# A change to a kernel

A Trainium2 kernel in raw Bass. Each change is traced through the code before it is run; then its result is given, and at the end why.

## The inputs

From the reference program:

~~~python
D_MODEL = 1024
BATCH = 1
SEQ = 1024
DEPTH = 2
N_MIXERS = 2
PLE_DIM = 256
ROPE_THETA = 10000.0
NORM_EPS = 1e-6
Q_BLOCK = 128
MLA_HEADS = 8
MLA_Q_RANK = 256
MLA_KV_RANK = 256
MLA_NOPE_DIM = 128
MLA_ROPE_DIM = 64
MLA_V_DIM = 128
MLA_WIDTH = MLA_HEADS * MLA_V_DIM
MLA_SPLITS = [MLA_Q_RANK, MLA_Q_RANK + MLA_KV_RANK, MLA_Q_RANK + MLA_KV_RANK + MLA_ROPE_DIM]
MLA_IN = MLA_Q_RANK + MLA_KV_RANK + MLA_ROPE_DIM + MLA_WIDTH
DSA_HEADS = 8
DSA_KV_HEADS = 2
DSA_HEAD_DIM = 128
DSA_WIDTH = DSA_HEADS * DSA_HEAD_DIM
IDX_HEADS = 8
IDX_DIM = 64
TOPK_MAX = 256
DSA_SIZES = [DSA_WIDTH, DSA_KV_HEADS * DSA_HEAD_DIM, DSA_KV_HEADS * DSA_HEAD_DIM,
             IDX_HEADS * IDX_DIM, IDX_DIM, IDX_HEADS, DSA_WIDTH]
DSA_SPLITS = [int(v) for v in np.cumsum(DSA_SIZES)[:-1]]
DSA_IN = int(sum(DSA_SIZES))
N_MLA_LAYERS = (DEPTH + 1) // 2
N_DSA_LAYERS = DEPTH // 2
kernel_name = "hybrid_mla_dsa_gated_ple"
_drawn_inputs = setup_inputs
def setup_inputs(seed: int = 0) -> dict:
    key = jax.random.key(seed)
    ks = jax.random.split(key, 20)
    def w(k, shape, fan_in):
        return jax.random.normal(k, shape, jnp.float32) * (fan_in ** -0.5)
    def gain(k, shape):
        return 1.0 + 0.02 * jax.random.normal(k, shape, jnp.float32)
    x = jax.random.normal(ks[0], (BATCH, SEQ, D_MODEL), jnp.float32)
    p = jax.random.normal(ks[1], (DEPTH, BATCH, SEQ, PLE_DIM), jnp.float32)
    offset = jax.random.randint(ks[2], (BATCH, 1), 0, 1024, dtype=jnp.int32)
    positions = jnp.arange(SEQ, dtype=jnp.int32)[None, :] + offset
    return {
        "x": x,
        "p": p,
        "positions": positions,
        "norm_in": gain(ks[3], (DEPTH, D_MODEL)),
        "mla_w_in": w(ks[4], (N_MLA_LAYERS, D_MODEL, MLA_IN), D_MODEL),
        "mla_q_norm": gain(ks[5], (N_MLA_LAYERS, MLA_Q_RANK)),
        "mla_kv_norm": gain(ks[6], (N_MLA_LAYERS, MLA_KV_RANK)),
        "mla_w_uq": w(ks[7], (N_MLA_LAYERS, MLA_Q_RANK, MLA_HEADS * (MLA_NOPE_DIM + MLA_ROPE_DIM)), MLA_Q_RANK),
        "mla_w_uk": w(ks[8], (N_MLA_LAYERS, MLA_KV_RANK, MLA_HEADS, MLA_NOPE_DIM), MLA_KV_RANK),
        "mla_w_uv": w(ks[9], (N_MLA_LAYERS, MLA_KV_RANK, MLA_HEADS, MLA_V_DIM), MLA_KV_RANK),
        "mla_w_out": w(ks[10], (N_MLA_LAYERS, MLA_WIDTH, D_MODEL), MLA_WIDTH),
        "dsa_w_in": w(ks[11], (N_DSA_LAYERS, D_MODEL, DSA_IN), D_MODEL),
        "dsa_w_out": w(ks[12], (N_DSA_LAYERS, DSA_WIDTH, D_MODEL), DSA_WIDTH),
        "ple_w_proj": w(ks[13], (DEPTH, PLE_DIM, D_MODEL), PLE_DIM),
        "ple_norm": gain(ks[14], (DEPTH, D_MODEL)),
        "ple_w_gate": w(ks[15], (DEPTH, D_MODEL, D_MODEL), D_MODEL),
        "final_norm": gain(ks[16], (D_MODEL,)),
    }
def setup_inputs(seed=0):
    import zlib
    import numpy as np
    out = dict(_drawn_inputs(seed))
    spreads = {}
    factors = {'norm_in': 8.0,
     'mla_q_norm': 8.0,
     'mla_kv_norm': 8.0,
     'ple_norm': 78.048,
     'final_norm': 23.399}
    for name, (base, spread) in spreads.items():
        noise = np.random.default_rng([zlib.crc32(name.encode()), seed]).standard_normal(out[name].shape)
        drawn = base * np.exp(spread * noise) if base else spread * noise
        out[name] = __import__('jax').numpy.asarray(drawn.astype(out[name].dtype))
    for name, factor in factors.items():
        out[name] = (out[name] * factor).astype(out[name].dtype)
    return out
~~~

## The kernel

This version passes the check below. Parts that the changes do not touch are left out, as marked.

~~~python
from contextlib import ExitStack
import numpy as np
import concourse.bass as bass
from concourse import mybir
ALU = mybir.AluOpType
ACT = mybir.ActivationFunctionType
F32 = mybir.dt.float32
F32R = mybir.dt.float32r
U32 = mybir.dt.uint32
I32 = mybir.dt.int32
AX_X = mybir.AxisListType.X
P = 128
S = 1024
D = 1024
T = S // P
KD = D // P
CW = 512
HEADS = 8
RANK = 256
NOPE, ROPE_D = 128, 64
MLA_SCALE = float(np.float32((NOPE + ROPE_D) ** -0.5))
HD = 128
# ... lines 23 to 26 left out
IDX_SCALE = float(IDX_DIM ** -0.5)
# ... lines 28 to 33 left out
HALF = HD // 2
# ... lines 35 to 38 left out
ACT_TILES = [5, 6, 7]
# ... lines 40 to 44 left out
RAW_SLOTS = 3
# ... lines 46 to 53 left out
FIRST_AT = {3: 0, 4: 1, 5: 2, 6: 3, 7: 4}
# ... lines 55 to 69 left out
        ("gate", "gate1", 0, CW, 0), ("gate", "gate1", CW, CW, 1)],
}
RES = ["ring0", "ring1", "headW"]
CHUNKS = [(lay, i) + c for lay in (0, 1) for i, c in enumerate(SEQ[lay])]
# ... lines 74 to 83 stand in the diff
    steps, now = [], {n: 0 for n in DMA_SEMS + PLAIN_SEMS}
    bank_free = {b: [] for b in range(8)}
    ring_at = {"A": 0, "B": 0}
    read_by = {}
    granules = [0]
    def add(kind, incs=None, ring=None, jobs=0, freed=None, wide=False, **kw):
        s = Step()
        s.kind, s.before = kind, dict(now)
        for n, k in (incs or {}).items():
            now[n] += k * (16 if n in DMA_SEMS else 1)
        s.after = dict(now)
        s.n = dict(kw)
        s.banks, s.free = [], []
        for j in range(jobs):
            if wide:
                first = (ring_at[ring] + 1) // 2 * 2 % 4
                ring_at[ring] = first + 2
                first += 4 if ring == "B" else 0
                banks = [first, first + 1]
            else:
                banks = [ring_at[ring] % 4 + (4 if ring == "B" else 0)]
                ring_at[ring] += 1
            need = {}
            for b in banks:
                for n, v in bank_free[b]:
                    need[n] = max(need.get(n, 0), v)
            s.banks.append(banks[0])
            s.free.append(sorted(need.items()))
            for b in banks:
                bank_free[b] = [(n, s.before[n] + j + 1) for n in freed]
        steps.append(s)
        return s
    def w(chunk, d, shared=False):
        lay, i, name, src, c0, n, buf = chunk
# ... lines 118 to 120 left out
        first = (lay, i) == (0, 0)
        done = "w0" if first or shared and d % 2 else "w"
        ld = "first_ld%d" % FIRST_AT[g] if g in FIRST_AT else "raw_ld%d" % (g % RAW_SLOTS)
# ... lines 124 to 151 left out
    def split4(src, slot, ready, cols=CW, **kw):
        return add("split4", {"b_full": 1, "hi": 1, "lo": 1}, ring="B", jobs=1, freed=["lo"],
                   src=src, slot=slot, ready=ready, cols=cols, **kw)
# ... lines 155 to 157 left out
        at = [c[:2] for c in CHUNKS].index((lay, i)) + 1
# ... lines 159 to 167 left out
        bank_free[s.banks[0]] = [("xadd", now["xadd"] + m + 1)]
        wo_banks[m] = s.banks[0]
    def proj(lay, i, job, freed, incs, **kw):
        c = chunk_of(lay, i)
        half = kw.pop("half", {"z": job // 4, "kpe": job, "kiwi": job}.get(c[2]))
        kw.setdefault("m", job % 4 if c[2] == "z" else 0)
        tiles = [job] if half is None else range(4 * half, 4 * half + 4)
        if "parts" not in kw:
            kw["parts"] = None
        begun = kw.get("begun")
        s = add("proj", dict(incs, a_full=1), ring=kw.pop("ring", "A"), jobs=0 if begun is not None else 1, freed=freed,
                lay=lay, chunk=i, name=c[2], cols=c[5],
                buf=c[6], job=job, half=half, w_ready=[w_after[(lay, i, d)] for d in range(KD)],
                act=max(lo_at[("act", t)] for t in tiles), **kw)
        if begun is not None:
            s.banks, s.free = [begun], [[]]
        read_by[RES[c[6]]] = ("a_full", s.after["a_full"])
        return s
# ... lines 186 to 195 left out
    def z_chunk(lay, i, base, prefetch=True, extra=None):
        for job in range(8):
# ... lines 198 to 210 left out
    def rope_job(lay, i, job, slot, extra_inc=None, **kw):
        inc = {"rot_in": 1, "rot": 1}
        inc.update(extra_inc or {})
        return proj(lay, i, job, ["rot"], inc, slot=slot, **kw)
# ... lines 215 to 222 left out
    first = chunk_of(0, 0)
# ... lines 224 to 243 left out
        group.append(c_job(t, group=group, parts=x_parts[0], tok=first_sums))
# ... lines 245 to 247 left out
    c_job(4, ring="B", group=None, parts=x_parts[1], tok=second_sums)
# ... lines 249 to 260 left out
    fk = [key_job(0, 1, job).after["fk"] for job in range(2)]
# ... lines 262 to 268 left out
        elif k in (4, 5):
# ... lines 270 to 332 left out
    z_chunk(0, 3, CW, prefetch=False, extra=z0_extra)
# ... lines 334 to 336 left out
    def s_step(lay, h, qb, q_ready, first=False, z_done=None, mask=None):
# ... lines 338 to 341 left out
        return dict(lay=lay, ps=n % 3, qb=qb, bank=s.banks[0], nb=s.after["nb"])
# ... lines 343 to 345 left out
        jobs = qb // 4 + 1
# ... lines 347 to 357 left out
    def hproj(h, names, first=0):
# ... lines 359 to 384 left out
        lo = {}
# ... lines 386 to 414 left out
        lo[7] = t_step(0, h, order[7], *pn[7])
# ... lines 416 to 430 left out
    add_at, cut_lo, sums_at, summed = {}, {0: [], 1: []}, {}, {}
    def sq_unit(n, half):
        first = sq_n.get(half, 0) == 0
        sq_n[half] = (sq_n.get(half, 0) + 1) % KD
        slot = sq_n["slot"] % 2
# ... lines 436 to 441 left out
        sums_at[half] = s.after["tok_rs"]
# ... lines 443 to 463 left out
        group, last = [], {}
# ... lines 465 to 468 left out
        for k, (j, half, m) in enumerate(WO_JOBS):
# ... lines 470 to 505 left out
        ld = add("ph_load", {"ph_ld": 1}, half=half, reader=reader).after["ph_ld"]
# ... lines 507 to 511 left out
        ld = p_half(1, ("lo", now["lo"]))
        ph = p_cut(ld)
        ld = p_half(0, ("lo", ph))
        end = {}
        for k, (j, half, m) in enumerate(GATE_JOBS):
# ... lines 517 to 548 left out
    def tail1():
        gj = 9
        ppw, last = wo_stage(1, 7, "ple1")
# ... lines 552 to 560 left out
        n, fin = 0, None
        for j in range(2):
            for i, t in enumerate(GATE_TILES):
# ... lines 564 to 582 left out
                if j == 1:
                    if i:
                        add("store_out", {"out_st": 1}, t=GATE_TILES[i - 1], fin=fin)
                    fin = add("final", {"sq": 1, "rstd": 1, "fin": 1}, t=t, ready=q.after["xadd"],
# ... lines 587 to 595 left out
    def idx_scores(t, heads):
        keys = (t + 1) * P
        for h in heads:
            add("idx", {"b_full": 1, "relu": 1, "sc": 1}, ring=next_ring(), jobs=1, freed=["relu"],
                wide=keys > CW, t=t, h=h, keys=keys, q_ready=lo_at["kiT%d" % (t // 4)], q_ld=qi_ready[t],
                x2=now["x2_st"], gfree=read_by["G"])
    fk = [key_job(1, 0, 0, parts=cut_lo[0], gz_free=now["gr"]).after["fk"]]
# ... lines 603 to 609 stand in the diff
                          x2=now["x2_st"]).after["rot"]
    def qi_split(t, ring="B"):
        ld = "qi_ld%d" % (t % 2)
        s = add("qi_split", {"b_full": 1, "hi": 1, "lo": 1, ld: 4}, ring=ring, jobs=1, freed=["lo"], slot=t % 2, rot=rot[t])
        stack_read[t] = s.after["hi"]
        qi_ready[t] = s.after[ld]
    def kv_job(t, ring="A"):
        slot = t % 2
        rope_job(1, 2, t, slot, extra_inc={"st%d" % slot: 1, "vcopy": 1}, st_before=now["st%d" % slot], ring=ring,
                 rs=sums_at[t // 4])
# ... lines 620 to 632 left out
    fk.append(key_job(1, 0, 1, parts=cut_lo[1], gz_free=now["gr"]).after["fk"])
# ... lines 634 to 637 left out
    rots.append(key_back(1, 1, fk[1], rs=sums_at[1]).after["rot"])
# ... lines 639 to 646 left out
    for t in range(FULL + 1, T):
# ... lines 648 to 651 left out
        if t + 2 < T:
            qi_job(t + 2, next_ring())
        else:
            kv_job(t - T + 3, next_ring())
# ... lines 656 to 661 stand in the diff
            first = not now["cand"]
            st = add("bit", {"cand": 1 if first else 0, "tally": len(ACT_TILES)}, bit=bits.pop(0), first=first)
            for b in (6, 7):
                bank_free[b] = bank_free[b] + [("tally", st.after["tally"])]
            return st
# ... lines 667 to 671 left out
    for t in range(KV_EARLY, T):
        for job in range(KV_EARLY) if t == KV_EARLY else ():
            ahead(next_chunk(1, 2), job)
        ahead(next_chunk(1, 2), t)
        st = search_begin()
        kv_job(t)
# ... lines 678 to 698 stand in the diff
    k_ready, v_ready, early, p0_stored = {}, {}, [], []
    def v_prep(g, ld, act_free):
        s = add("v_split", {"hi": 1, "lo": 1}, g=g, ld=ld, act_free=act_free)
# ... lines 702 to 707 stand in the diff
            kind, incs, kw = after_bits.pop(0)
            add(kind, incs, **kw)
# ... lines 710 to 720 stand in the diff
            w(chunk_of(1, 7), k // 2 - 4)
        if k == 14:
            for qb in order[:2]:
                ps = att["n"] % 3
                early.append((0, qb, e_step(s_step(1, 0, qb, max(first_q["ready"], k_ready[0]), first=True, mask=mask_made[qb])), ps))
# ... lines 726 to 733 stand in the diff
    while after_bits:
        kind, incs, kw = after_bits.pop(0)
        add(kind, incs, **kw)
    read_by["G"] = ("found", now["found"])
    act_free = now["a_full"]
    ld = first_q["next"]
# ... lines 740 to 742 left out
        hh, g, lo = ready_pv.pop(0)
# ... lines 744 to 748 left out
        lo = t_step(1, hh, qq, pn, ps)
# ... lines 750 to 753 left out
    for h in range(HEADS):
        if h and h + 1 < HEADS:
            ld = t2_load("q", h + 1, rd)
        for i, qb in enumerate(order):
            if h == 0 and i >= 2:
                for t in MASKS[0:3] if i == 2 else [MASKS[i]]:
                    mask_made[t] = add("mask", {"mk": 1}, t=t, a_full=act_free, first=t == MASKS[0]).after["mk"]
            pv = bool(ready_pv) and i % 2 == 1
            if h or i >= 2:
# ... lines 763 to 768 stand in the diff
                    transposes()
                waiting.append((h, qb, e_step(args), ps))
            if pv and i != 3:
                outputs()
# ... lines 773 to 778 left out
            if i == 6 and h == 0:
# ... lines 780 to 782 left out
                rd = ("b_full", s.after["b_full"])
            if i == 6 and h == 1:
                rd = v_prep(1, ld2, act_free)
# ... lines 786 to 802 left out
def build(nc, x_t, in_cols, p, positions, w_in0, q_norm, kv_norm, w_uq, w_uk, w_uv, w_out0, w_in1, w_out1,
# ... lines 804 to 807 left out
    with ExitStack() as ctx:
# ... lines 809 to 811 left out
        ring = [sb("ring_hi", 2 * KD * CW, F32R), sb("ring_lo", 2 * KD * CW, F32R)]
# ... lines 813 to 820 left out
        xr = sb("xr", T * D)
        raw = sb("raw", RAW_SLOTS * CW)
        p0 = sb("p0", 1024)
        p1 = sb("p1", 1024)
        cs = sb("cs", 1024)
        t2 = sb("t2", 1024)
        gz = sb("gz", 1024)
        ident = sb("ident", P)
# ... lines 829 to 834 left out
        psum = ctx.enter_context(nc.psum_tensor("psum", [P, 8 * CW], F32))
        sem = {n: ctx.enter_context(nc.semaphore(n)) for n in DMA_SEMS + PLAIN_SEMS}
        z_dram = [nc.dram_tensor("z_scratch%d" % l, [D, S], F32, kind="Internal").ap() for l in range(2)]
        x2_dram = nc.dram_tensor("x2_scratch", [D, S], F32, kind="Internal").ap()
        q_dram = nc.dram_tensor("q_scratch", [S, D], F32, kind="Internal").ap()
        kv_dram = nc.dram_tensor("kv_scratch", [S, CW], F32, kind="Internal").ap()
# ... lines 841 to 844 left out
        rs = small[:, 16:24]
# ... lines 846 to 860 left out
        def bank(b, n=CW):
            return psum[:, b * CW:b * CW + n]
# ... lines 863 to 906 left out
        def pt_at(part, buf, kt, c0, n):
            at = PT0 + buf * 2048 + kt * 256 + c0
            return act[part][:, at:at + n]
        def pt_tiles(part, buf, qb, kt, kts):
            at = PT0 + buf * 2048 + kt * 256
# ... lines 912 to 915 left out
        def kT1(part, g, c0, n):
            at = (4 + c0 // CW) * S + g * CW + c0 % CW
            return act[part][:, at:at + n]
        def v1(part, g, c0, n):
            at = (6 + c0 // CW) * S + g * CW + c0 % CW
# ... lines 921 to 926 stand in the diff
            return (kpe, head_w)[slot][part][:, c0:c0 + n]
        def mask_at(t):
            if t < T - 1:
                return ring[0][:, KD * CW + SCORE_AT[t]:KD * CW + SCORE_AT[t + 1]]
# ... lines 931 to 976 left out
        def in4(ap):
            return ap.rearrange("p (a b) -> p a b", b=P)
# ... lines 979 to 993 left out
        def _(sp):
            for s in steps:
# ... lines 996 to 1002 left out
                    sp.dma_start(t2[:, 0:RANK], q_norm.partition_broadcast(P)).then_inc(sem["lat_ld"], 16)
                    sp.dma_start(t2[:, RANK:2 * RANK], kv_norm.partition_broadcast(P)).then_inc(sem["lat_ld"], 16)
# ... lines 1005 to 1009 left out
                    sp.wait_ge(sem["lo"], s.after["lo"])
# ... lines 1011 to 1017 left out
                    sp.wait_ge(sem["lo"], s.after["lo"])
# ... lines 1019 to 1023 left out
                                         ).then_inc(sem["qi_ld%d" % n["slot"]], 16)
                elif k == "pe_load":
                    sp.wait_ge(sem["pe_st0"], n["stored"][0])
                    sp.wait_ge(sem["pe_st1"], n["stored"][1])
                    sp.wait_ge(sem["a_full"], n["reader"])
# ... lines 1029 to 1036 left out
                    ld = sem[n["ld"]] if k == "w_first" else sem["raw_ld%d" % slot]
# ... lines 1038 to 1062 left out
                    sp.wait_ge(sem[n["reader"][0]], n["reader"][1])
                    sp.dma_start(gz[:], final_norm.partition_broadcast(P)).then_inc(sem["gain"], 16)
                elif k == "tables":
                    sp.wait_ge(sem["trig"], s.after["trig"])
                    sp.dma_start(cs_dram, cs[:]).then_inc(sem["cs_st"], 16)
                elif k == "cs_load":
                    sp.wait_ge(sem["xsum"], n["read"])
                    sp.wait_ge(sem["cs_st"], 16)
                    sp.dma_start(cs[:], cs_dram).then_inc(sem["cs_ld"], 16)
                elif k == "proj" and n["name"] == "z":
                    sp.wait_ge(sem["zs"], s.after["zs"])
                    f = n["base"] + (n["job"] % 4) * P
# ... lines 1075 to 1088 stand in the diff
                    sp.wait_ge(sem["z_st1"], n["stored"][1])
                    h = n["h"]
                    sp.dma_start(gz[:], z_dram[n["lay"]][h * P:(h + 1) * P, :]).then_inc(sem["z_ld"], 16)
                elif k == "xin":
                    sp.wait_ge(sem["b_full"], n["rows_free"])
# ... lines 1094 to 1096 left out
                        sp.wait_ge(sem["x2_st"], n["x2"])
                    src = x_t if n["lay"] == 0 else x2_dram
                    sp.dma_start(p1[:, n["slot"] * CW:(n["slot"] + 1) * CW],
                                 src[n["n"] * P:(n["n"] + 1) * P, n["half"] * CW:(n["half"] + 1) * CW]
                                 ).then_inc(sem["xin%d" % n["slot"]], 16)
                elif k == "ph_load":
                    sp.wait_ge(sem[n["reader"][0]], n["reader"][1])
                    sp.dma_start(t2[:].rearrange("p (r s) -> p r s", r=2),
                                 p[0].rearrange("(r p) s -> p r s", p=P)[:, :, n["half"] * CW:(n["half"] + 1) * CW]
                                 ).then_inc(sem["ph_ld"], 16)
                elif k == "p_load":
                    sp.wait_ge(sem[n["reader"][0]], n["reader"][1])
# ... lines 1109 to 1111 left out
                                 ).then_inc(sem["p_ld%d" % n["slot"]], 16)
                elif k == "save_x":
                    sp.wait_ge(sem["xadd"], n["ready"])
                    sp.dma_start(x2_dram[n["n"] * P:(n["n"] + 1) * P, n["half"] * CW:(n["half"] + 1) * CW],
                                 x_unit(n["n"], n["half"])).then_inc(sem["x2_st"], 16)
                elif k == "t2_load":
                    sp.wait_ge(sem[n["reader"][0]], n["reader"][1])
# ... lines 1119 to 1126 stand in the diff
                elif k == "k0_load":
                    sp.wait_ge(sem["st0"], n["stored"][0])
                    sp.wait_ge(sem["st1"], n["stored"][1])
                    sp.dma_start(p1[:].rearrange("p (t c) -> p t c", c=P),
                                 kv_dram[:, 0:P].rearrange("(t p) c -> p t c", p=P)).then_inc(sem["k0_ld"], 16)
                elif k == "store_out":
                    sp.wait_ge(sem["fin"], n["fin"])
                    t = n["t"]
                    sp.dma_start(out[t * P:(t + 1) * P, :].rearrange("p (d c) -> p d c", c=P), x_tile(t)).then_inc(sem["out_st"], 16)
            sp.wait_ge(sem["out_st"], total["out_st"])
# ... lines 1137 to 1139 left out
            def linked(ins):
                chain[0] += 1
                ins.then_inc(sem["pool_chain"], 1)
                pool.wait_ge(sem["pool_chain"], chain[0])
# ... lines 1144 to 1147 left out
                    nc.gpsimd.tensor_copy(ones_r[:], kpe[0][:, 0:P].bitcast(F32)).then_inc(sem["ones"], 1)
# ... lines 1149 to 1156 left out
                    nc.gpsimd.memset(minus_half, -0.5).then_inc(sem["consts"], 1)
                    pool.wait_ge(sem["consts"], 1)
# ... lines 1159 to 1162 left out
                        pool.wait_ge(sem[n["reader"][0]], n["reader"][1])
# ... lines 1164 to 1178 left out
                    pool.wait_ge(sem["w_hi"], s.after["w_hi"])
# ... lines 1180 to 1182 left out
                    pool.wait_ge(sem["pe_st0"], n["stored"][0])
                    pool.wait_ge(sem["pe_st1"], n["stored"][1])
                    nc.gpsimd.memset(t2[:, 0:S - P], 0.0)
                    nc.gpsimd.tensor_copy(t2[:, S - P:S], tri[:]).then_inc(sem["strip"], 1)
                elif k == "mask_first":
                    t = n["t"]
                    pool.wait_ge(sem["found"], s.before["found"])
                    nc.gpsimd.tensor_scalar(mask_first(t), score_at(t), -1.0, -NEG, ALU.add, ALU.mult).then_inc(sem["mk"], 1)
                elif k == "mask":
                    t = n["t"]
                    pool.wait_ge(sem["found"], s.before["found"])
                    if n["first"]:
                        pool.wait_ge(sem["a_full"], n["a_full"])
# ... lines 1196 to 1231 left out
        def _(act_e):
# ... lines 1233 to 1235 left out
            for s in steps:
# ... lines 1237 to 1311 left out
                elif k == "key_back" and n["lay"] == 0:
                    act_e.wait_ge(sem["b_full"], s.after["b_full"])
                    nc.scalar.activation(low_keys(n["job"]), in4(bank(s.banks[0]))[:, :, ROPE_D:2 * ROPE_D],
                                         ACT.Copy).then_inc(sem["k_low"], 1)
                elif k == "pe_split":
                    stored = "pe_st%d" % (n["t"] % 2)
                    if s.before[stored]:
                        act_e.wait_ge(sem[stored], s.before[stored])
                    act_e.wait_ge(sem["b_full"], s.after["b_full"])
                    nc.scalar.activation(turned_at(n["t"])[:, 0:CW].bitcast(F32R), bank(s.banks[0]), ACT.Copy,
                                         scale=MLA_SCALE).then_inc(sem["hi"], 1)
                elif k == "bit":
                    act_e.wait_ge(sem["cand"], s.after["cand"])
                    act_e.wait_ge(sem["lo"], s.before["lo"])
                    for t in ACT_TILES:
                        i = SEARCH.index(t)
                        if s.before["tally"] or t != ACT_TILES[0]:
                            act_e.wait_ge(sem["tally"], s.before["tally"] + ACT_TILES.index(t))
                        nc.scalar.activation(bank(6, (t + 1) * P), score_at(t), ACT.Sign,
                                             bias=u_cand.bitcast(F32)[:, i:i + 1], scale=-1.0,
                                             accum_out=cnt[:, i:i + 1]).then_inc(sem["tally"], 1)
                elif k == "sel":
                    t = n["t"]
                    i = SEARCH.index(t)
                    act_e.wait_ge(sem["thr"], 1)
                    if n["side_free"]:
                        act_e.wait_ge(sem["found"], n["side_free"])
                    nc.scalar.activation(side_at(t), score_at(t), ACT.Sign, bias=u_cand.bitcast(F32)[:, i:i + 1],
                                         scale=-1.0, accum_out=cnt[:, i:i + 1]).then_inc(sem["sgn"], 1)
                elif k == "proj":
                    name, b = n["name"], s.banks[0]
                    if name == "z":
                        slot = n["slot"]
                        at = gate_rows(s)
# ... lines 1346 to 1393 left out
                elif k == "idx":
# ... lines 1395 to 1405 left out
                    nc.scalar.activation(relu_slot(k, n["keys"]), scores_in(s.banks[0], n["keys"]), ACT.Relu,
                                         scale=IDX_SCALE).then_inc(sem["relu"], 1)
                elif k == "E":
                    ps, keys = n["ps"], (n["qb"] + 1) * P
                    act_e.wait_ge(sem["nb"], n["nb"])
                    nc.scalar.activation(rows[ps][:, 0:keys], rows[ps][:, 0:keys], ACT.Exp, bias=nb[:, ps:ps + 1],
                                         scale=-1.0,
# ... lines 1413 to 1415 left out
                        kts = min(4, n["qb"] + 1 - 4 * j)
                        split_hi(s, j, pt_tiles(0, n["pbuf"], n["qb"], 4 * j, kts), in4(bank(b, kts * P)))
                elif k == "og_split":
                    d, half = n["d"], n["half"]
# ... lines 1420 to 1425 stand in the diff
                    nc.scalar.activation(v1_all(0, n["g"]), t2[:].rearrange("p (a b) -> p a b", b=CW),
                                         ACT.Copy).then_inc(sem["hi"], 1)
        @block.vector
        def _(dve):
            chain = [0]
            def linked(ins):
                chain[0] += 1
                ins.then_inc(sem["dve_chain"], 1)
                dve.wait_ge(sem["dve_chain"], chain[0])
# ... lines 1435 to 1457 left out
            for s in steps:
# ... lines 1459 to 1475 left out
                elif k == "dg":
                    dve.wait_ge(sem["dg_hi"], s.after["dg_hi"])
                    for i, t in enumerate(dg_tiles(n["half"])):
                        last = nc.vector.scalar_tensor_tensor(dg_at(1, n["half"], i), ident[:], rs[:, t:t + 1],
                                                              dg_at(0, n["half"], i).bitcast(F32), ALU.mult, ALU.subtract)
                    last.then_inc(sem["dg_lo"], 1)
                elif k == "tab":
                    dve.wait_ge(sem["cs_ld"], n["cs"])
# ... lines 1484 to 1491 stand in the diff
                    c = n["gain"] * KD + n["d"]
                    dve.wait_ge(sem["hi"], s.after["hi"])
                    nc.vector.scalar_tensor_tensor(act_at(1, n["d"], n["half"] * CW, CW), x_unit(n["d"], n["half"]),
                                                   gcol[:, c:c + 1], act_at(0, n["d"], n["half"] * CW, CW).bitcast(F32),
                                                   ALU.mult, ALU.subtract).then_inc(sem["lo"], 1)
                elif k == "sq_unit" and not n["first"]:
                    half = n["half"]
                    dve.wait_ge(sem["xsq"], s.after["xsq"])
# ... lines 1500 to 1556 left out
                elif k == "proj":
                    name, b = n["name"], s.banks[0]
                    if name == "z":
# ... lines 1560 to 1565 left out
                        if s.before["z_st%d" % slot]:
                            dve.wait_ge(sem["z_st%d" % slot], s.before["z_st%d" % slot])
                        nc.vector.tensor_tensor(gate_rows(s), bank(b), row_half(n["half"], "row") if n["lay"] else rs_row(n["half"]),
                                                ALU.mult).then_inc(sem["zr"], 1)
                    elif name == "kpe":
                        slot = n["slot"]
                        dve.wait_ge(sem["a_full"], s.after["a_full"])
# ... lines 1573 to 1579 stand in the diff
                        if name == "qi":
                            dve.wait_ge(sem["cs_ld"], n["cs"])
                            dve.wait_ge(sem["x2_st"], n["x2"])
                            if n["stack_read"]:
                                dve.wait_ge(sem["hi"], n["stack_read"])
                            rotate(s, bank(b).rearrange("p (g u e) -> p g u e", u=2, e=32), 8, 32,
# ... lines 1586 to 1594 stand in the diff
                                   trig_tile(cos_all, job, 1, g), trig_tile(sin_all, job, 1, g),
                                   [st[:, 0:g * HD].rearrange("p (g u e) -> p g u e", u=2, e=HALF)])
                    elif name == "c":
                        dve.wait_ge(sem["rstd"], s.after["rstd"])
                        dve.wait_ge(sem["lat_ld"], 32)
# ... lines 1600 to 1775 left out
                elif k == "PV":
                    h, g = n["h"], n["g"]
                    dve.wait_ge(sem["b_full"], s.after["b_full"])
                    dve.wait_ge(sem["z_ld"], n["z_ld"])
                    dst = xr[:].rearrange("p (t c) -> p t c", c=D)[:, 2 * g:2 * g + 2, h * P:(h + 1) * P]
                    nc.vector.tensor_tensor(dst, in4(bank(s.banks[0], 256)), in4(gz[:, g * 256:(g + 1) * 256]),
                                            ALU.mult).then_inc(sem["og"], 1)
# ... lines 1783 to 1788 stand in the diff
                                            v1_all(0, n["g"]).bitcast(F32), ALU.subtract).then_inc(sem["lo"], 1)
        @block.tensor
        def _(pe):
            def product(dst, lhs, rhs, start, stop):
# ... lines 1793 to 1795 left out
            def bank_free(s, j=0):
                for name, v in s.free[j]:
                    pe.wait_ge(sem[name], v)
# ... lines 1799 to 1810 left out
            for s in steps:
# ... lines 1812 to 1843 left out
                elif k == "split4":
                    pe.wait_ge(sem[n["ready"][0]], n["ready"][1])
                    bank_free(s)
                    if n["src"] == "xr":
                        src = xr[:, n["t"] * D:n["t"] * D + CW]
                    else:
                        src = (t2 if n["src"] == "t2" else p1)[:, n["j"] * CW:(n["j"] + 1) * CW]
                    for i in range(4):
# ... lines 1852 to 1857 stand in the diff
                    for i in range(4):
                        last = nc.tensor.transpose(bank(s.banks[0])[:, i * P:(i + 1) * P],
                                                   qi_stack(n["slot"])[:, i * P:(i + 1) * P], ident[:])
                    last.then_inc(sem["b_full"], 1)
                elif k == "key_back":
                    pe.wait_ge(sem["fk"], n["fk"])
                    bank_free(s)
                    src = gz[:, n["job"] * CW:(n["job"] + 1) * CW] if n["lay"] else key_rows(n["job"])
# ... lines 1866 to 2062 left out
~~~

## The check

Each version is built for the chip and then run in the instruction-level simulator with its race detector on. The run must end, and the outputs must be finite and agree with the reference within bounds. A version can fail by a data race, a semaphore race, a deadlock, NaN or inf, wrong values, a read of memory that it has not written, or a refusal by the build. The simulator fills memory that was never written with NaN and refuses most reads of bytes that still belong to an earlier tile.

## Change 1, to the kernel above

~~~diff
--- before.py
+++ after.py
@@ -74,10 +74,10 @@
 DMA_SEMS = (["raw_ld%d" % i for i in range(RAW_SLOTS)] + ["first_ld%d" % i for i in FIRST_AT.values()] +
             ["x_ld%d" % i for i in range(2 * KD)] +
             ["const_ld", "gain", "z_st0", "z_st1", "z_ld", "xin0", "xin1", "p_ld0", "p_ld1",
-             "x2_st", "ph_ld", "st0", "st1", "cs_st", "cs_ld", "t2_ld", "k0_ld", "lat_ld", "pe_st0", "pe_st1", "pe_ld0", "pe_ld1", "qi_ld0", "qi_ld1", "out_st"])
+             "x2_st", "ph_ld", "st0", "st1", "cs_st", "cs_ld", "t2_ld", "k0_ld", "lat_ld", "pe_st0", "pe_st1", "pe_ld0", "pe_ld1", "q_swap0", "q_swap1", "tab_ld", "qi_ld0", "qi_ld1", "out_st"])
 PLAIN_SEMS = ["a_full", "b_full", "hi", "lo", "sq", "rstd", "xn", "w", "zs", "rot_in", "rot",
               "xadd", "sg", "pp", "relu", "sc", "nb", "ex", "pn", "og", "stage", "trig",
-              "consts", "ones", "strip", "xsq", "xacc", "tok_ms", "tok_rs", "dg_hi", "dg_lo", "rb", "zr", "gr", "xt", "xsum", "mk", "vcopy", "found", "thr", "sgn", "widx", "w_hi", "w0", "fk", "tally", "cand", "pool_chain", "dve_chain", "fin", "k_low"]
+              "consts", "ones", "strip", "xsq", "xacc", "tok_ms", "tok_rs", "dg_hi", "dg_lo", "rb", "zr", "gr", "xt", "xsum", "qp", "tt", "scaled", "mk", "vcopy", "found", "thr", "sgn", "widx", "w_hi", "w0", "fk", "tally", "cand", "pool_chain", "dve_chain", "fin", "k_low"]
 class Step:
     pass
 def plan():
@@ -603,7 +603,7 @@
     x_cut(1, range(KD), "in1", gate_end[1])
     cs = add("cs_load", {"cs_ld": 1}, read=now["xsum"])
     def scale_tables(half):
-        add("tab", None, half=half, cs=cs.after["cs_ld"], rs=sums_at[half])
+        add("tab", {"scaled": 1}, half=half, cs=cs.after["cs_ld"], rs=sums_at[half])
     rot, qi_ready, stack_read = {}, {}, {}
     def qi_job(t, ring="A"):
         rot[t] = rope_job(1, 1, t, t % 2, cs=cs.after["cs_ld"], stack_read=stack_read.get(t - 2), ring=ring,
@@ -656,6 +656,8 @@
         idx_scores(t, range(4, IDX_HEADS))
         add("idx_mask", None, t=t)
     read_by["G"] = ("sc", now["sc"])
+    idx_read = ("b_full", now["b_full"])
+    add("tab_turn", {"b_full": 2, "tt": 2, "tab_ld": 4}, ring="B", jobs=2, freed=["tt"], scaled=now["scaled"], sc=now["sc"])
     bits = [31 - i for i in range(32)]
     def search_begin():
         if bits:
@@ -678,21 +680,30 @@
         search_end(st)
         if t == 5:
             search()
+    q_pending = []
+    def q_job(i, job):
+        slot = job % 2
+        proj(1, i, job, ["qp"], {"qp": 1, "q_swap%d" % slot: 2}, slot=slot, half=job // 4, m=job % 4,
+             st_before=now["st%d" % slot], added=now["rot"])
+        q_pending.append(dict(slot=slot, head=4 * (i - 3) + job % 4, half=job // 4, qp=now["qp"], swapped=now["q_swap%d" % slot]))
+    def q_add():
+        kw = q_pending.pop(0)
+        add("q_add", {"rot": 1, "st%d" % kw["slot"]: 1}, **kw)
     for i in (3, 4):
         for t in range(T):
             ahead(next_chunk(1, i), t)
             slot = t % 2
             st = search_begin()
-            rope_job(1, i, t, slot, extra_inc={"st%d" % slot: 1}, base=(i - 3) * CW, st_before=now["st%d" % slot])
+            q_job(i, t)
+            if len(q_pending) > 1:
+                q_add()
             search_end(st)
-    q_stored = (now["st0"], now["st1"])
     def t2_load(what, i, reader):
-        return add("t2_load", {"t2_ld": 1}, what=what, i=i, reader=reader, stored=q_stored).after["t2_ld"]
+        return add("t2_load", {"t2_ld": 1}, what=what, i=i, reader=reader, stored=first_q["stored"]).after["t2_ld"]
     def q_prep(h, ld):
-        s = None
-        for j in range(2):
-            s = split4("t2", 0, ("t2_ld", ld), dest="qT", slot2=h % 2, j=j)
-        return s.after["lo"], ("b_full", s.after["b_full"])
+        s = add("q_split", {"hi": 1, "lo": 1}, slot=h % 2, ld=ld, free=q_read[h - 2] if h > 1 else idx_read)
+        return s.after["lo"], ("lo", s.after["lo"])
+    q_read = {}
     first_q = {}
     after_bits = [("last_step", {"thr": 1}, {})]
     after_bits += [("sel", {"found": 1, "sgn": 1}, {"t": t, "side_free": max(0, j - 1)}) for j, t in enumerate(SELECT)]
@@ -702,6 +713,11 @@
         v_ready[g] = s.after["lo"]
         return ("lo", s.after["lo"])
     def z_extra(k):
+        if k == 0:
+            q_add()
+            first_q["stored"] = (now["st0"], now["st1"])
+            first_q["ld"] = t2_load("q", 0, t2_free)
+            first_q["k0"] = add("k0_load", {"k0_ld": 1}, stored=first_q["stored"]).after["k0_ld"]
         if k in TWO_ROUNDS:
             search()
         if not bits and 8 <= k < 14 and after_bits:
@@ -710,11 +726,11 @@
             if kw.get("t") in order[:2]:
                 mask_made[kw["t"]] = add("mask_first", {"mk": 1}, t=kw["t"]).after["mk"]
         if k == 10:
-            first_q["ready"], rd = q_prep(0, ld)
+            first_q["ready"], rd = q_prep(0, first_q["ld"])
             first_q["v_ld"] = t2_load("v", 0, rd)
         if k == 12:
             for j in range(2):
-                k_ready[0] = split4("p1", 0, ("k0_ld", k0.after["k0_ld"]), dest="kT", g=0, j=j).after["lo"]
+                k_ready[0] = split4("p1", 0, ("k0_ld", first_q["k0"]), dest="kT", g=0, j=j).after["lo"]
         if k == 13:
             first_q["next"] = t2_load("q", 1, v_prep(0, first_q["v_ld"], now["a_full"]))
         if k in (9, 11, 13):
@@ -726,8 +742,7 @@
             kind, incs, kw = after_bits.pop(0)
             add(kind, incs, **kw)
             p0_stored.extend(gate_free[j] for j in range(2))
-    ld = t2_load("q", 0, ("b_full", now["b_full"]))
-    k0 = add("k0_load", {"k0_ld": 1}, stored=q_stored)
+    t2_free = ("b_full", now["b_full"])
     add("silu_room", {}, rot=now["rot"])
     z_chunk(1, 5, 0, extra=z_extra)
     z_chunk(1, 6, CW, prefetch=False, extra=z_extra)
@@ -763,6 +778,7 @@
                 ps = att["n"] % 3
                 args = s_step(1, h, qb, max(q_at[h], k_ready[h // GROUP]), z_done=p0_stored if h == 0 and i == 2 else None,
                               mask=mask_made[qb])
+                q_read[h] = ("a_full", now["a_full"])
                 if i == 3 and pv:
                     outputs()
                 if len(waiting) > 1:
@@ -921,6 +937,14 @@
             return act[part][:, at:at + n]
         def v1_all(part, g):
             return act[part][:, 6 * S:8 * S].rearrange("p (a b) -> p a b", b=S)[:, :, g * CW:(g + 1) * CW]
+        cosT, sinT = xr[:, 36 * P:44 * P], xr[:, 44 * P:52 * P]
+        turned_tab = xr[:, 52 * P:60 * P]
+        def tiles_of(table, odd):
+            return table.rearrange("p (t c) -> p t c", c=P)[:, odd::2, :]
+        def q_side(slot):
+            return turned_tab[:, slot * CW:(slot + 1) * CW]
+        def q_swapped(slot):
+            return p0[:, slot * CW:(slot + 1) * CW]
         def mask_first(t):
             return xr[:, 36 * P:36 * P + 7 * P] if t == 6 else xr[:, 43 * P:51 * P]
         def qT1(part, slot, c0, n):
@@ -1075,14 +1099,29 @@
                     half = n["job"] // 4
                     sp.dma_start(z_dram[n["lay"]][f:f + P, half * CW:(half + 1) * CW],
                                  gate_rows(s)).then_inc(sem["z_st%d" % n["slot"]], 16)
-                elif k == "proj" and n["name"] in ("q", "kv"):
+                elif k == "proj" and n["name"] == "kv":
                     sp.wait_ge(sem["rot"], s.after["rot"])
-                    if n["name"] == "kv":
-                        sp.wait_ge(sem["vcopy"], s.after["vcopy"])
+                    sp.wait_ge(sem["vcopy"], s.after["vcopy"])
                     t = n["job"]
-                    dst = (kv_dram[t * P:(t + 1) * P, :] if n["name"] == "kv"
-                           else q_dram[t * P:(t + 1) * P, n["base"]:n["base"] + CW])
-                    sp.dma_start(dst, p1[:, n["slot"] * CW:(n["slot"] + 1) * CW]).then_inc(sem["st%d" % n["slot"]], 16)
+                    sp.dma_start(kv_dram[t * P:(t + 1) * P, :], p1[:, n["slot"] * CW:(n["slot"] + 1) * CW]
+                                 ).then_inc(sem["st%d" % n["slot"]], 16)
+                elif k == "proj" and n["name"] == "q":
+                    sp.wait_ge(sem["qp"], s.after["qp"])
+                    sp.wait_ge(sem["rot"], n["added"])
+                    for a, b in ((0, HALF), (HALF, 0)):
+                        sp.dma_start(q_swapped(n["slot"])[a:a + HALF], q_side(n["slot"])[b:b + HALF]
+                                     ).then_inc(sem["q_swap%d" % n["slot"]], 16)
+                elif k == "q_add":
+                    sp.wait_ge(sem["rot"], s.after["rot"])
+                    sp.dma_start(q_dram[n["head"] * P:(n["head"] + 1) * P, n["half"] * CW:(n["half"] + 1) * CW],
+                                 p1[:, n["slot"] * CW:(n["slot"] + 1) * CW]).then_inc(sem["st%d" % n["slot"]], 16)
+                elif k == "tab_turn":
+                    sp.wait_ge(sem["tt"], s.after["tt"])
+                    sp.wait_ge(sem["sc"], n["sc"])
+                    for into, source in ((cosT, cosT), (sinT, turned_tab)):
+                        for row, odd in ((HALF, 0), (0, 1)):
+                            sp.dma_start(tiles_of(into, odd)[row:row + HALF], tiles_of(source, odd)[HALF - row:P - row]
+                                         ).then_inc(sem["tab_ld"], 16)
                 elif k == "z_load":
                     sp.wait_ge(sem[n["reader"][0]], n["reader"][1])
                     sp.wait_ge(sem["z_st0"], n["stored"][0])
@@ -1119,8 +1158,10 @@
                     sp.wait_ge(sem["st0"], n["stored"][0])
                     sp.wait_ge(sem["st1"], n["stored"][1])
                     i = n["i"]
-                    src = {"q": q_dram[:, i * P:(i + 1) * P] if n["what"] == "q" else None,
-                           "k": kv_dram[:, (i % 2) * P:(i % 2) * P + P],
+                    if n["what"] == "q":
+                        sp.dma_start(t2[:], q_dram[i * P:(i + 1) * P, :]).then_inc(sem["t2_ld"], 16)
+                        continue
+                    src = {"k": kv_dram[:, (i % 2) * P:(i % 2) * P + P],
                            "v": kv_dram[:, 256 + (i % 2) * P:256 + (i % 2) * P + P]}[n["what"]]
                     sp.dma_start(t2[:].rearrange("p (t c) -> p t c", c=P),
                                  src.rearrange("(t p) c -> p t c", p=P)).then_inc(sem["t2_ld"], 16)
@@ -1420,6 +1461,22 @@
                     act_e.wait_ge(sem["og"], s.after["og"])
                     act_e.wait_ge(sem["b_full"], n["act_free"])
                     nc.scalar.activation(in4(act_at(0, d, half * CW, CW)), og_at(d, half), ACT.Copy).then_inc(sem["hi"], 1)
+                elif k == "tab_turn":
+                    act_e.wait_ge(sem["sc"], n["sc"])
+                    for j, into in enumerate((cosT, sinT)):
+                        act_e.wait_ge(sem["b_full"], s.before["b_full"] + j + 1)
+                        for odd in range(2):
+                            r = odd * HALF
+                            src = in4(bank(s.banks[j]))[r:r + HALF]
+                            if j:
+                                nc.scalar.activation(tiles_of(turned_tab, odd)[r:r + HALF], src, ACT.Copy, scale=2.0 * odd - 1.0)
+                            last = nc.scalar.activation(tiles_of(into, odd)[r:r + HALF], src, ACT.Copy,
+                                                        scale=-1.0 if j and odd else 1.0)
+                        last.then_inc(sem["tt"], 1)
+                elif k == "q_split":
+                    act_e.wait_ge(sem["t2_ld"], n["ld"])
+                    act_e.wait_ge(sem[n["free"][0]], n["free"][1])
+                    nc.scalar.activation(qT1(0, n["slot"], 0, S), t2[:], ACT.Copy).then_inc(sem["hi"], 1)
                 elif k == "v_split":
                     act_e.wait_ge(sem["t2_ld"], n["ld"])
                     act_e.wait_ge(sem["a_full"], n["act_free"])
@@ -1484,8 +1541,9 @@
                     dve.wait_ge(sem["tok_rs"], n["rs"])
                     t = 4 * n["half"]
                     factor = rs[:, t:t + 4].unsqueeze(2).to_broadcast([P, 4, HALF])
-                    linked(nc.vector.tensor_tensor(sin_all[:, t:t + 4], sin_all[:, t:t + 4], factor, ALU.mult))
-                    linked(nc.vector.tensor_tensor(cos_all[:, t:t + 4], cos_all[:, t:t + 4], factor, ALU.mult))
+                    nc.vector.tensor_tensor(sin_all[:, t:t + 4], sin_all[:, t:t + 4], factor, ALU.mult)
+                    nc.vector.tensor_tensor(cos_all[:, t:t + 4], cos_all[:, t:t + 4], factor, ALU.mult).then_inc(sem["scaled"], 1)
+                    dve.wait_ge(sem["scaled"], s.after["scaled"])
                 elif k == "silu_room":
                     dve.wait_ge(sem["rot"], n["rot"])
                 elif k == "x_cut":
@@ -1573,7 +1631,16 @@
                         dve.wait_ge(sem["rb"], 2)
                         nc.vector.tensor_tensor(key_rows(slot), bank(b), rs_row(n["half"]),
                                                 ALU.mult).then_inc(sem["fk"], 1)
-                    elif name in ("qi", "kv", "q"):
+                    elif name == "q":
+                        slot, c = n["slot"], n["half"] * CW
+                        dve.wait_ge(sem["a_full"], s.after["a_full"])
+                        dve.wait_ge(sem["tt"], 2)
+                        dve.wait_ge(sem["tab_ld"], 64)
+                        if n["st_before"]:
+                            dve.wait_ge(sem["st%d" % slot], n["st_before"])
+                        nc.vector.tensor_tensor(p1[:, slot * CW:(slot + 1) * CW], bank(b), cosT[:, c:c + CW], ALU.mult)
+                        nc.vector.tensor_tensor(q_side(slot), bank(b), sinT[:, c:c + CW], ALU.mult).then_inc(sem["qp"], 1)
+                    elif name in ("qi", "kv"):
                         dve.wait_ge(sem["a_full"], s.after["a_full"])
                         slot, job = n["slot"], n["job"]
                         st = p1[:, slot * CW:(slot + 1) * CW]
@@ -1586,9 +1653,8 @@
                                    trig_tile(cos_all, job, 2, 8), trig_tile(sin_all, job, 2, 8),
                                    [qi_stack(job).rearrange("p (g u e) -> p g u e", u=2, e=32)])
                         else:
-                            g = 4 if name == "q" else 2
-                            if name == "kv":
-                                dve.wait_ge(sem["vcopy"], s.after["vcopy"])
+                            g = 2
+                            dve.wait_ge(sem["vcopy"], s.after["vcopy"])
                             if n["st_before"]:
                                 dve.wait_ge(sem["st%d" % slot], n["st_before"])
                             rotate(s, bank(b, g * HD).rearrange("p (g u e) -> p g u e", u=2, e=HALF), g, HALF,
@@ -1783,6 +1849,15 @@
                 elif k == "og_split":
                     d, half = n["d"], n["half"]
                     split_lo(s, 0, in4(act_at(1, d, half * CW, CW)), og_at(d, half), in4(act_at(0, d, half * CW, CW)))
+                elif k == "q_add":
+                    at = p1[:, n["slot"] * CW:(n["slot"] + 1) * CW]
+                    dve.wait_ge(sem["qp"], n["qp"])
+                    dve.wait_ge(sem["q_swap%d" % n["slot"]], n["swapped"])
+                    nc.vector.tensor_tensor(at, at, q_swapped(n["slot"]), ALU.add).then_inc(sem["rot"], 1)
+                elif k == "q_split":
+                    dve.wait_ge(sem["hi"], s.after["hi"])
+                    nc.vector.tensor_tensor(qT1(1, n["slot"], 0, S), t2[:], qT1(0, n["slot"], 0, S).bitcast(F32),
+                                            ALU.subtract).then_inc(sem["lo"], 1)
                 elif k == "v_split":
                     dve.wait_ge(sem["hi"], s.after["hi"])
                     nc.vector.tensor_tensor(v1_all(1, n["g"]), t2[:].rearrange("p (a b) -> p a b", b=CW),
@@ -1852,6 +1927,14 @@
                         last = nc.tensor.transpose(bank(s.banks[0])[:, i * P:(i + 1) * P], src[:, i * P:(i + 1) * P],
                                                    ident[:])
                     last.then_inc(sem["b_full"], 1)
+                elif k == "tab_turn":
+                    pe.wait_ge(sem["scaled"], n["scaled"])
+                    for j in range(2):
+                        bank_free(s, j)
+                        for i in range(4):
+                            last = nc.tensor.transpose(bank(s.banks[j])[:, i * P:(i + 1) * P],
+                                                       cs[:, j * CW + i * P:j * CW + (i + 1) * P], ident[:])
+                        last.then_inc(sem["b_full"], 1)
                 elif k == "qi_split":
                     pe.wait_ge(sem["rot"], n["rot"])
                     bank_free(s)
~~~

### Trace

1. Hunks in order.
- Semaphore lists: adds `q_swap0/1`, `tab_ld` (DMA) and `qp`, `tt`, `scaled` (plain).
- `scale_tables`: increments `scaled`.
- `tab_turn` is added after the index scores: ring B, two banks, freed by `tt`; `idx_read` is recorded.
- Chunks 3 and 4: `q_job`/`q_add` replace `rope_job`; `t2_load` and `q_prep` change; `q_split` is new.
- `z_extra(0)`: last `q_add`, first q load and `k0_load`.
- `q_read[h]` is recorded after each `s_step`.
- Views: `cosT`, `sinT`, `turned_tab` in `xr[36P:60P]`; `q_swapped` in `p0`.
- SP: swap DMAs, store of the sum, table DMAs, plain q load.
- ACT: `tab_turn`, `q_split`. DVE: `tab`, q products, `q_add`, `q_split`. PE: table transposes.

2. Semaphores. `{"tab_ld": 4}` is multiplied by 16 to 64, matching four DMAs and `wait_ge(sem["tab_ld"], 64)`. `q_swap` has 2 per job, hence 32, matching the two DMAs. `tt` ends at 2, `scaled` at 2, `qp` at 16. All agree.

3. `tab` without `linked`. Sine and cosine write different columns; the second carries `scaled`, then `dve.wait_ge(sem["scaled"], s.after["scaled"])`. The Trainium skill states that VectorE is strict FIFO and warns that a same-engine read-after-write needs a semaphore. That wait follows the second op, so later readers are covered. `tab_turn` on PE waits `n["scaled"]` = 2 before reading `cs`.

4. `tab_turn` values. Block i of `cs` is two token tiles by 64 frequencies. Transposed, rows 0..63 hold tile 2i and rows 64..127 tile 2i+1. `tiles_of(into, odd)[r:r+HALF]` with r = 64·odd takes each to its own tile's columns; shapes are [64,4,128] on both sides. For j = 0 the DMA with row=64, odd=0 copies rows `[0:64]` into `[64:128]`, and row=0, odd=1 copies `[64:128]` into `[0:64]`: `cosT` is full.
For j = 1, `sinT` gets + on even tiles' upper rows and − on odd tiles' lower rows. `turned_tab` gets −1 for even and +1 for odd. After the DMAs `sinT` is +sin in rows 0..63 and −sin in rows 64..127, on every tile. The order cosine-then-sine inside `cs` stands in lines left out.

5. Rotation. `q_side` = x1·sin above, −x2·sin below. The swap `(0, HALF), (HALF, 0)` gives −x2·sin above and x1·sin below. The sum is x1·cos − x2·sin and x2·cos + x1·sin, the usual rotation. The head is on partitions and tokens on columns, and `cosT[:, c:c + CW]` with c = half·512 matches `half=job // 4`. The token scale is inside the tables, since `scale_tables` multiplied them by `rs`.

6. Is `xr[36P:60P]` free? ACT waits `sc`, which follows the reads of the relu slots, and the `idx` steps already carry `x2=now["x2_st"]`. SP waits `tt` and `sc`. `xr` is 64P wide, so 60P fits. Later, `mask_first` overwrites 36P..51P on Pool after `found`; those increments come after `last_step`, later on DVE than the q products. Whether search scratch lies here stands in lines left out.

7. q slots, first trips. Job 0: slot 0, DVE waits `tt`, `tab_ld`, `st0`, writes `p1[0:512]` and `q_side(0)`, increments `qp` to 1. SP waits `qp` 1 and `rot` ≥ `added`, which is every earlier rotation, so `p0` has no rotation scratch still in use. Job 1: slot 1, then `q_add` of job 0 waits `qp` 1 and `q_swap0` 32. Job 2: `q_side(0)` is rewritten. Could a swap still be reading it? DVE has already waited 32 in job 0's `q_add`. Its `st_before` includes job 0's store, so `p1` is safe. Its swap DMA waits `rot` including that `q_add`, so `p0[0:512]` has been read.

8. Middle and last. Chunk 4, job 0: `head` = 4·1+0 = 4, slot 0, after chunk 3's job 6 has been added; the queue holds job 7. Job 15 leaves one pending, taken in `z_extra(0)`. `st0`/`st1` are read after that, so `first_q["stored"]` counts all stores, and `k0_load` overwrites `p1` only afterwards.

9. `rot` now counts `q_add` too. Could increments from two producers meet one wait? The first `q_add` waits its swap, whose issue waited for all earlier `rot`. They are ordered.

10. PSUM. The bank is freed by `qp`, on the second product; both reads precede it in DVE order. `tab_turn` frees each bank by `tt` 1 and 2, as ACT increments after its copies. A later ACT `bit` write into banks 6 and 7 is on the same queue as those copies.

11. `silu_room` was taken with `rot` before job 15's `q_add`. Could a gate write hit `p0[512:1024]` too early? `rot` covers job 14, hence slot 0 is free for z job 0. The slot-1 gate product is a DVE write, and job 15's `q_add` precedes z job 1 on DVE if the extra call runs with its own job. Gate row placement and the call's position stand in lines left out. This is the riskiest place.

12. `q_split`. `t2[:]` load is [128,1024] from `q_dram[i*P:(i+1)*P, :]`, dimensions legal. ACT waits `t2_ld` and `free`; DVE waits `hi`, subtracts, increments `lo`; the next `t2` load can use ("lo", ...) because the DVE read is last and follows the ACT read. For h = 0, `idx_read` covers index readers of `kpe`. For h = 1, `head_w`: the load of q head 1 follows `v_prep`, whose ACT op waited `a_full` at k = 13, so earlier projections have finished reading. For h > 1, `q_read[h - 2]` is the final score step if that step counts `a_full`; its line is left out.

13. Deadlock. At each q job SP waits `qp`, made by DVE from a PE product whose weight loads precede it on SP. `q_add` on DVE waits a swap issued in an earlier SP step. No cycle appears. `first_q["k0"]` and `["ld"]` are set at k = 0 and read at k = 10 and 12.

14. Operands. ACT reads and writes at partitions 0 and 64; `q_add` has two SBUF inputs both starting at partition 0; the DMAs touch SBUF and DRAM only. All legal.

15. No printed line gives a fault. The riskiest new access is the swap through `p0` next to the gate rows, whose own write there is covered by `dve.wait_ge(sem["q_swap%d" % n["slot"]], n["swapped"])`. The forecast is a pass, with remaining doubt about a race over the shared regions whose lines are not shown.

Verdict before the run: it passes the check (chance of passing: 75 in 100).

### Result

The version failed with a data race.

~~~text
RaceCondition: Single-core race (core 0)
WRITE(psum) without proper synchronization with prior op READ(psum) which is Activation instruction #501, but this WRITE is only synchronized with Activation instructions through #500.
Prior Instruction I-3556 : ACT Activation wait:S[b_full]>=291 out=[dt.float32@xr_set+4608:[[8192, 64], [256, 4], [1, 128]]] in=[dt.float32@psum_set+3072:[[4096, 64], [1, 512]], 0, 1, 0] func=ActivationFunctionType.Copy 
Current Instruction I-3565 : ACT Activation wait:S[lo]>=237 out=[dt.float32@psum_set+3072:[[4096, 128], [1, 768]], dt.float32@small_set+67:[[128, 128], [1, 1]]] in=[dt.float32@xr_set+1920:[[8192, 128], [1, 768]], dt.float32@bits_u_set+15:[[36, 128], [1, 1]], -1, 0] func=ActivationFunctionType.Sign  update:S[tally]++1
~~~

## Trying a fix

The message sets a read of bank 6 (`psum_set+3072`, 6·512) by Activation #501, I-3556, against a later Activation write there, I-3565. The first is the j = 0, odd = 0 copy of `tab_turn` into `cosT` (`xr_set+4608`, 36·128). The second is the first `bit` scan, tile 5, 768 columns. Before it ACT waits only `cand` and `lo`; the `tally` wait is skipped. Neither covers #501, and one queue does not order this pair for the check. The added `tab_turn` set it off. Both banks are rewritten, so the first `bit` needs `tt` at 2; later ones follow through `tally`. Likewise job 15's `q_add` reads `p0[512:1024]` after `silu_room` took its `rot`; z rows likely rewrite it from DVE, so a second `silu_room` belongs behind it.

~~~diff
--- before.py
+++ after.py
@@ -716,4 +716,5 @@
         if k == 0:
             q_add()
+            add("silu_room", {}, rot=now["rot"])
             first_q["stored"] = (now["st0"], now["st1"])
             first_q["ld"] = t2_load("q", 0, t2_free)
@@ -1364,4 +1365,6 @@
                 elif k == "bit":
                     act_e.wait_ge(sem["cand"], s.after["cand"])
+                    if n["first"]:
+                        act_e.wait_ge(sem["tt"], 2)
                     act_e.wait_ge(sem["lo"], s.before["lo"])
                     for t in ACT_TILES:
~~~

`tt` reaches 2 only after the last of the six table copies, so the first scan follows every read of banks 6 and 7. ACT issued those copies earlier and they need no scan, so no cycle arises. The second `silu_room` waits on a `rot` that DVE has already issued and changes no count. The remaining risk is a second race, hidden so far, in shared `xr`, `p0` or `head_w` regions whose users stand in left-out lines. Chance of passing: 72 in 100.

The patched version passed the check.

The run confirms that the added waits remove the reported race and that none follows in the simulator; the patched version was not run on a chip. The `tt` wait cures the fault by ordering all six copies before the first scan. The second `silu_room` was not tested alone and rests on a guess about left-out gate lines, so it may be order beyond need. The change itself stays whole.

## Why change 1 failed

The deciding rule comes from the message: queue order within ACT does not count as completion, so a write needs a wait that covers the earlier read. The planner's freed entry for `tt` reaches PE alone, while the search writes its banks outside the ring. Before the change the last ring users were likely covered by `relu`, `sc` or `lo`.

Chip harm is unclear: the Trainium skill's page "PSUM — Partial Sum Buffer" calls ScalarE's queue strict FIFO and five copies lie between the reported read and the write, but that does not settle same-engine write-after-read.

The trace in hindsight. Step 10 went wrong in what it concluded from a true sentence: "A later ACT `bit` write into banks 6 and 7 is on the same queue as those copies." It named the exact pair and closed it by queue order, assuming that an ACT operation issued later finds an earlier one complete. Step 3 had already declined that assumption for VectorE, where it relied on the wait on `scaled`.

The printed code shows the gap: the waits on `tt` stand in SP's table DMAs, DVE's q products and PE's bank frees, and none in the `bit` branch. The explicit `tally` wait between consecutive ACT writes of bank 6 also showed that the kernel does not lean on queue order there.

Step 15 therefore ranked the wrong access as riskiest, and its sentence "No printed line gives a fault" was false. Whether the slot-1 gate doubt of step 11 was a fault is not shown by this run, since the patched version adds a wait for it.

To carry over. When a change adds a reader to ring PSUM banks under a new semaphore, check every writer that addresses those banks directly, outside the ring's bookkeeping, for a wait that covers the new reads, on that semaphore or on one whose counted increment is ordered after them, including a writer on the reader's own engine.
